# Hybrid RWKV and sliding-window attention layer with squared-ReLU feed-forward, prefill and decode

A Trainium2 kernel in Tile, and a series of changes to it. Each change is traced through the code, then its result is given.

The kernel runs one layer over 1,024 prefill tokens and 8 decode tokens, with the large fp32 projections split into high and low F32R parts and done as three matmuls per K tile, in `mm3` or, for `w_down`, in the last loop. For each of four token chunks it normalises, projects, runs the RWKV recurrence (`front`, `back`) and windowed attention (`attn`), and stores the mixed result in the DRAM tile `mixd`; the decode tokens go through `sample` and `decode` into `mixs`. `out_proj` then adds the residual, and a last loop computes the feed-forward network. The helper `run` advances Python generators in turn, so their `yield` points fix the code order of interleaved streams. Semaphores are generated from the tracked reads and writes, and a tag's slot passes on when every access to the earlier tile is done.

## The inputs

The reference program's inputs, by name, type and shape:

~~~text
x_prompt: float32 [1, 1024, 1024]
x_sample: float32 [8, 1, 1024]
state_wkv: float32 [1, 8, 8, 64, 64]
state_shift: float32 [1, 8, 1, 1696]
cache_k_win: float32 [1, 8, 128, 2, 64]
cache_v_win: float32 [1, 8, 128, 2, 64]
norm_mix_w: float32 [1, 1024]
w_in: float32 [1, 1024, 2464]
mu_shift: float32 [1, 1696]
w0: float32 [1, 512]
w_decay_up: float32 [1, 32, 512]
a0: float32 [1, 512]
w_a_up: float32 [1, 32, 512]
w_g_up: float32 [1, 96, 512]
k_k: float32 [1, 512]
k_a: float32 [1, 512]
r_k: float32 [1, 8, 64]
ln_x_w: float32 [1, 512]
ln_x_b: float32 [1, 512]
q_norm_w: float32 [1, 64]
k_norm_w: float32 [1, 64]
sinks: float32 [1, 8]
w_out: float32 [1, 1024, 1024]
norm_ffn_w: float32 [1, 1024]
w_ffn_up: float32 [1, 1024, 4096]
w_ffn_down: float32 [1, 4096, 1024]
~~~

## The kernel

This version passes the check below. Parts that the changes do not touch are left out, as marked.

~~~python
import math
from contextlib import ExitStack
import numpy as np
import concourse.bacc as bacc
import concourse.bass as bass
import concourse.tile as tile
from concourse import mybir
from concourse.bass_utils import run_bass_kernel_spmd
F32 = mybir.dt.float32
F32R = mybir.dt.float32r
ALU = mybir.AluOpType
AF = mybir.ActivationFunctionType
AX = mybir.AxisListType
MUL, ADD, SUB, MAX, POW = ALU.mult, ALU.add, ALU.subtract, ALU.max, ALU.pow
NT = 1032
NP = 1024
NS = 8
QS = [(0, 256), (256, 256), (512, 256), (768, 264)]
OC = [(0, 256), (256, 512), (768, 264)]
WR, WH, SM = 4, 3, 3
CW = math.exp(-0.5)
RMS_EPS = 1e-6
LNX_EPS = 64e-5
NEG = -1e30
CST = {}
def _consts():
    parts, off = [], 0
    def add(name, a):
        nonlocal off
        a = np.asarray(a, np.float32)
        b = np.zeros((128, a.shape[1]), np.float32)
        b[: a.shape[0]] = a
        CST[name] = (off, a.shape[1])
        parts.append(b)
        off += a.shape[1]
    i = np.arange(128)
# ... lines 37 to 63 left out
def _rope_tables():
    inv = (500000.0 ** (-np.arange(8) * 0.125)).astype(np.float32)
    pos = np.concatenate([np.arange(NP), np.full(NS, 2048)]).astype(np.float32)
    ang = (inv[:, None] * pos[None]).astype(np.float32).astype(np.float64)
    c = np.ones((128, NT), np.float32)
    s = np.zeros((128, NT), np.float32)
    for r in range(128):
        if r % 64 < 16:
            c[r] = np.cos(ang[r % 8])
            s[r] = np.sin(ang[r % 8])
    return np.stack([c, s], 1)
PF = {}
def layout(inp):
# ... lines 77 to 80 left out
    def tiles(w):
        K, F = w.shape
        return w.reshape(2, K // 256, 128, F // 128, 128).transpose(3, 0, 2, 1, 4)
# ... lines 84 to 86 left out
    for p in range(4):
        for b in range(3):
            order.append(w[:, 512 * b + 128 * p:512 * b + 128 * p + 128])
    order.append(w[:, 1696:])
    d["w_in"] = tiles(np.concatenate(order, 1))
    d["w_wl"] = w[:, 1536:1568].reshape(2, 4, 128, 32).transpose(0, 2, 1, 3)
# ... lines 93 to 96 left out
    def add(name, v, rows=128):
        v = v.reshape(-1, rows)
        b = np.ones((v.shape[0], 128), np.float32)
        b[:, :rows] = v
        PF[name] = sum(c.shape[0] for c in cols)
        cols.append(b)
    mu = g["mu_shift"][0]
    add("mu_wl", mu[1536:1568], 32)
# ... lines 105 to 116 left out
    d["sinks_s"] = np.tile(g["sinks"][0], 8)[:, None]
# ... lines 118 to 122 left out
    def bhx(v):
        return np.broadcast_to(v.reshape(v.shape[0], 8, 1, 64), (8, 8, 2, 64)).reshape(128, 64)
    def half(v):
        return np.broadcast_to(v.reshape(v.shape[0], 8, 2, 32), (8, 8, 2, 32)).reshape(128, 32)
    one = lambda n: g[n].reshape(1, 512)
    d["sp1"] = np.stack([bhx(mu[None, :512]), bhx(mu[None, 512:1024]), bhx(sh[:, :512]), bhx(sh[:, 512:1024]),
                         bhx(one("k_k")), bhx(one("k_a")), bhx(one("r_k")), bhx(one("a0"))], 1)
    d["sp2"] = np.stack([half(mu[None, 1024:1536]), half(sh[:, 1024:1536]), half(one("ln_x_w")), half(one("ln_x_b"))], 1)
    d["state"] = g["state_wkv"][0].reshape(128, 2048)
    d["ck_f"] = g["cache_k_win"][0].transpose(2, 3, 0, 1).reshape(128, 8, 128)
    d["cv_t"] = g["cache_v_win"][0].transpose(1, 0, 2, 3).reshape(128, 8, 128)
    d["ck"] = g["cache_k_win"][0].reshape(8, 128, 128)
    d["cv"] = g["cache_v_win"][0].reshape(8, 128, 128)
    d["cst"], d["x0"] = _consts()
    d["ropet"] = _rope_tables()
    return {k: np.ascontiguousarray(v, dtype=np.float32) for k, v in d.items()}
OUTS = {
# ... lines 140 to 143 left out
    "o_vwp": (128, 128),
    "o_wkvs": (128, 2048),
    "o_shs": (8, 1696),
    "o_kws": (8, 128, 128),
    "o_vws": (8, 128, 128),
}
def build(tc, A, stop=None):
    nc = tc.nc
    V, S, G, T, SP = nc.vector, nc.scalar, nc.gpsimd, nc.tensor, nc.sync
    PSUM = bass.MemoryType.PSUM
    es = ExitStack()
    def pool(name, side=None, space=None):
        kw = dict(reuse_waits="tile") if space is None else dict(space=space)
        if side:
            kw["side"] = side
        return tc.tile_pool(name=name, bufs=1, **kw)
    def act(out, in_, func=AF.Copy, **kw):
        S.activation(out=out, in_=in_, func=func, **kw)
    def tt(e, out, a, b, op):
        e.tensor_tensor(out=out, in0=a, in1=b, op=op)
    def ts(e, out, a, s1, op0, s2=None, op1=None):
        if op1 is None:
            e.tensor_scalar(out=out, in0=a, scalar1=s1, scalar2=None, op0=op0)
        else:
            e.tensor_scalar(out=out, in0=a, scalar1=s1, scalar2=s2, op0=op0, op1=op1)
    def stt(out, a, s, b, op0, op1):
        V.scalar_tensor_tensor(out=out, in0=a, scalar=s, in1=b, op0=op0, op1=op1)
    def mm(out, lhsT, rhs, start=True, stop=True):
        T.matmul(out, lhsT, rhs, start=start, stop=stop)
    def red(out, in_, op):
        V.tensor_reduce(out=out, in_=in_, op=op, axis=AX.X)
    def bc(ap, shape):
        return ap.to_broadcast(shape)
    PS = {}
    def psum_phase(name, bufs):
        if PS:
            PS["cm"].__exit__(None, None, None)
        cm = pool(name, space=PSUM)
        PS.update(cm=cm, p=cm.__enter__(), b=bufs)
    def pt(shape, tag, name):
        return PS["p"].tile(shape, F32, tag=tag, bufs=PS["b"][tag], name=name)
    def run(*streams):
        live = [(iter(gens), [], width) for gens, width in streams]
        while live:
            for st in list(live):
                src, active, width = st
                while len(active) < width:
                    g = next(src, None)
                    if g is None:
                        break
                    active.insert(0, g)
                for g in list(active):
                    if next(g, active) is active:
                        active.remove(g)
                if not active and len(active) < width:
                    g = next(src, None)
                    if g is None:
                        live.remove(st)
                    else:
                        active.append(g)
    const = es.enter_context(pool("const", "left"))
    dram = es.enter_context(pool("dram", space=bass.MemoryType.DRAM))
    wp = es.enter_context(pool("w", "left"))
    rwc = es.enter_context(pool("rwc", "right"))
    zone = ExitStack()
    hp = zone.enter_context(pool("h", "left"))
    ap_ = zone.enter_context(pool("attn", "left"))
    rws = ExitStack()
    xsp = [rws.enter_context(pool(f"xs{i}", "right")) for i in range(2)]
    rp = rws.enter_context(pool("rw", "right"))
    rf = rws.enter_context(pool("rwf", "right"))
    psum_phase("psA", {"d": 2, "e": 2, "a": 2, "c": 1, "y": 1})
    XT = {}
    def load_x(c):
        c0, n = QS[c]
        xt = hp.tile([128, 8, n], F32, tag="xt", bufs=1, name="xt")
        for k in range(0, 8, 2):
            SP.dma_start(xt[:, k:k + 2, :], A["xT"][:, k:k + 2, c0:c0 + n])
        XT[c] = xt
    load_x(0)
    ncst = sum(n for _, n in CST.values())
    cst = const.tile([128, ncst], F32, name="cst")
    SP.dma_start(cst, A["cst"])
    C = {k: cst[:, o:o + n] for k, (o, n) in CST.items()}
    ident = C["ident"]
    npf = PF["n"]
    pf = const.tile([128, npf], F32, name="pf")
    SP.dma_start(pf, A["pf"])
    def par(n, i=0):
        return pf[:, PF[n] + i:PF[n] + i + 1]
    pm = const.tile([128, 1], F32, name="pm")
    G.memset(pm, -0.5)
    mixd = dram.tile([128, 8, NT], F32, name="mixd")
    zscr = dram.tile([3, 8, 512], F32, name="zscr")
    lop = [0, 1, 1]
    def load_half(src, M=128):
        raw = wp.tile([128, 4, M], F32, tag="wr", bufs=WR, name="wraw")
        SP.dma_start(raw, src)
        hi = wp.tile([128, 4, M], F32R, tag="wh", bufs=WH, name="whi")
        act(hi, raw)
        lo = wp.tile([128, 4, M], F32R, tag="wl", bufs=WH, name="wlo")
        lop[0] += 1
        tt(G if lop[1] and lop[0] % 3 == 0 else V, lo, raw, hi.bitcast(F32), SUB)
        return hi, lo
    def mm3(ps, w, xh, xl):
        for k in range(8):
            hi, lo = w[k // 4]
            j = k % 4
            mm(ps, hi[:, j, :], xh[:, k, :], start=(k == 0), stop=False)
            mm(ps, hi[:, j, :], xl[:, k, :], start=False, stop=False)
            mm(ps, lo[:, j, :], xh[:, k, :], start=False, stop=(k == 7))
    def split(hi, lo, src, e=None):
        act(hi, src)
        tt(e or V, lo, src, hi.bitcast(F32), SUB)
    def rms_bcast(pl, ssq, n, name):
# ... lines 259 to 262 left out
        rs = pl.tile([128, 4], F32, tag="rs", bufs=2, name="rs_" + name)[:, :nb]
# ... lines 264 to 270 left out
    HH = [None, None]
    def hprep(c):
# ... lines 273 to 275 left out
        xt = XT[c]
        e = V if c == 0 else G
        ssq = hp.tile([128, 384], F32, tag="ssq", bufs=1, name="ssq")
        if n % 128:
            G.memset(ssq[:, n:384], 1.0)
        for k in range(8):
            if k == 0:
                act(ssq[:, :n], xt[:, k, :], AF.Square)
            else:
                sq = hp.tile([128, n], F32, tag="hf", bufs=3, name="sq")
                act(sq, xt[:, k, :], AF.Square)
                tt(e, ssq[:, :n], ssq[:, :n], sq, ADD)
        yield
        pb = rms_bcast(hp, ssq, n, f"m{c}")
        hi = hp.tile([128, 8, n], F32R, tag="hh", bufs=1, name="hh")
        lo = hp.tile([128, 8, n], F32R, tag="hl", bufs=1, name="hl")
        for k in range(8):
            hf = hp.tile([128, n], F32, tag="hf", bufs=3, name="hf")
            stt(hf, xt[:, k, :], par("norm_mix_w", k), pb, MUL, MUL)
            split(hi[:, k, :], lo[:, k, :], hf, G if k % 2 else V)
        HH[:] = [hi, lo]
        if c < 3:
            load_x(c + 1)
    def dense(src, M, c, consumer):
        n = QS[c][1]
        w = [load_half(src[i], M) for i in range(2)]
        ps = pt([M, n], "d", "ps_d")
        mm3(ps, w, *HH)
        r = consumer(c, n, ps)
        if r is not None:
            yield from r
        yield
    dv = rwc.tile([128, 14 + 4 * 6], F32, name="dv")
# ... lines 309 to 316 left out
    fp = rwc.tile([128, 4, 4], F32, name="fp")
    for j in range(2):
        for h in range(2):
            rows = slice(64 * h, 64 * h + 64)
            a, b = (18, 22) if j == h else (26, 26)
            V.tensor_copy(fp[rows, j, :], dv[rows, a:a + 4])
            V.tensor_copy(fp[rows, 2 + j, :], dv[rows, b:b + 4])
    fsc = lambda j, p: fp[:, j, p:p + 1]
    fof = lambda j, p: fp[:, 2 + j, p:p + 1]
    nkk, ha0 = [lambda p, o=o: dv[:, o + p:o + p + 1] for o in (14, 30)]
    wdec = rwc.tile([33, 512], F32, name="wdec")
    SP.dma_start(wdec, A["w_dec"])
    wga = rwc.tile([128, 512], F32, name="wga")
    SP.dma_start(wga, A["w_ga"])
    ssf = rwc.tile([128, 2, 8], F32, name="ssf")
    SP.dma_start(ssf, A["ssf"])
    ps9 = rwc.tile([128, 20, 9], F32, name="ps9")
    G.memset(ps9[:, 19, :], 0.0)
    mixs = rwc.tile([128, 8, 8], F32, name="mixs")
    pcol = rwc.tile([128, 14, 2], F32, name="pcol")
    qs = rwc.tile([128, 4, 8], F32, name="qs")
    qb = rwc.tile([128, 8, 8], F32, name="qb")
    G.memset(qb, 0.0)
    krs = rwc.tile([128, 8], F32, name="krs")
    sinks = rwc.tile([128, 8], F32, name="sinks")
    sinks_s = rwc.tile([64, 1], F32, name="sinks_s")
    SP.dma_start(sinks, A["sinks"])
    SP.dma_start(sinks_s, A["sinks_s"])
    def p9(i, P, rows, o):
        G.tensor_copy(ps9[:rows, i, 0:8], P[:rows, o:o + 8])
        G.tensor_copy(ps9[:rows, i, 8:9], P[:rows, o - 1:o])
    def shifted(rows, mui, dst_fn, i9):
        def consumer(c, n, ps):
            P = hp.tile([128, 1 + n], F32, tag="P", bufs=2, name="P")[:rows]
            act(P[:, 1:], ps)
            if c == 0:
                G.memset(P[:, 0:1], 0.0)
            else:
                G.tensor_copy(P[:, 0:1], pcol[:rows, mui, (c + 1) % 2:(c + 1) % 2 + 1])
            G.tensor_copy(pcol[:rows, mui, c % 2:c % 2 + 1], P[:, n:n + 1])
            a = hp.tile([128, n], F32, tag="Pa", bufs=1, name="Pa")[:rows]
            ts(G, a, P[:, 1:], dv[:rows, mui:mui + 1], MUL, 0.0, ADD)
            mu = pf[:rows, PF["mu_wl"] + mui:PF["mu_wl"] + mui + 1]
            dst_fn(c, n, P, a, mu)
            if c == 3:
                p9(i9, P, rows, n - 7)
        return consumer
    TW, GL, XQ = {}, {}, {}
    def lora(c):
        n = QS[c][1]
        tw = TW[c] = rwc.tile([33, n], F32, tag="tw", bufs=2, name="tw")
        gl = GL[c] = rwc.tile([128, n], F32, tag="gl", bufs=2, name="gl")
        G.memset(tw[32:33, :], 1.0)
        def dst(t, j, rows):
            def f(c, n, P, a, mu):
                m = min(n, 256)
                stt(t[:rows, :m], P[:, :m], mu, a[:, :m], MUL, ADD)
                if m < n:
                    stt(t[:rows, m:], ssf[:rows, j, :], mu, a[:, m:], MUL, ADD)
                if j == 0:
                    act(t[0:32, :], t[0:32, :], AF.Tanh)
                else:
                    act(t[0:96, :], t[0:96, :], AF.Tanh, scale=0.5)
                    ts(G, t[0:96, :], t[0:96, :], 0.5, MUL, 0.5, ADD)
            return f
        yield dense(A["w_wl"], 32, c, shifted(32, 0, dst(tw, 0, 32), 19))
        yield dense(A["w_in"][0], 128, c, shifted(128, 1, dst(gl, 1, 128), 18))
    def pair_tiles(c):
        yield from lora(c)
        xq = XQ[c] = xsp[c % 2].tile([128, 12, 256], F32, tag="xq", bufs=1, name="xq")
        for p in range(4):
            for j in range(3):
                def dst(c, n, P, a, mu, j=j, p=p):
                    stt(xq[:, 3 * p + j, :], P[:, 0:256], mu, a[:, 0:256], MUL, ADD)
                yield dense(A["w_in"][1 + 3 * p + j], 128, c, shifted(128, 2 + 4 * j + p, dst, 4 * j + p))
    def ctile(name, bufs=2):
        return ap_.tile([128, 264], F32, tag=name, bufs=bufs, name=name)
    def head_rs(sq, n, name):
# ... lines 395 to 398 left out
        rs = ap_.tile([128, 3, 2], F32, tag="hrs", bufs=2, name="hrs")
# ... lines 400 to 407 left out
    def bcast_rs(pb, rs, n):
        nb = (n + 127) // 128
        rep = ap_.tile([128, 3, 2, 64], F32, tag="rep", bufs=1, name="rep")
        V.tensor_copy(rep[:, :nb], bc(rs[:, :nb, :].unsqueeze(3), [128, nb, 2, 64]))
        for b in range(nb):
            w = min(128, n - 128 * b)
            mm(pb[:, 128 * b:128 * b + w], rep[:w, b].rearrange("p a b -> p (a b)"), ident[:w, :w])
    RT = {}
    def rope(out, xin, c, n):
        t1 = ctile("t1", 1)
        tt(G, t1[:, :n], xin, RT[c][:, 0, :n], MUL)
        ps = pt([128, n], "e", "ps_rope")
        mm(ps, C["rope"], xin)
        tt(V, out, ps, RT[c][:, 1, :n], MUL)
        tt(V, out, out, t1[:, :n], ADD)
    KR, KS, VT, QT = {}, {}, {}, {}
    def kcons(c, n, ps):
        c0 = QS[c][0]
        RT[c] = hp.tile([128, 2, n], F32, tag="ropet", bufs=1, name="ropet")
        SP.dma_start(RT[c], A["ropet"][:, :, c0:c0 + n])
        sq, kw = ctile("qsq"), ctile("qw")
        act(sq[:, :n], ps, AF.Square)
        act(kw[:, :n], ps)
        if c == 3:
            p9(16, kw, 128, 256)
        kr = KR[c] = ap_.tile([128, 128 + n], F32, tag="kr", bufs=2, name="kr")
        ks = KS[c] = ap_.tile([128, 384], F32, tag="ks", bufs=2, name="ks")
        if c:
            G.tensor_copy(kr[:, 0:128], KR[c - 1][:, 256:384])
            G.tensor_copy(ks[:, 0:128], KS[c - 1][:, 256:384])
        yield
        rs = head_rs(sq, n, "krs")
        yield
        pb = pt([128, n], "e", "pb_k")
        bcast_rs(pb, rs, n)
        stt(kw[:, :n], kw[:, :n], par("k_w"), pb, MUL, MUL)
        yield
        rope(kr[:, 128:128 + n], kw[:, :n], c, n)
        act(ks[64:128, 128:384], kr[0:64, 128:384])
        act(ks[0:64, 128:384], kr[64:128, 128:384])
        if c == 3:
            G.tensor_copy(krs, kr[:, 384:392])
    def vcons(c, n, ps):
        vw = ctile("qw")
        act(vw[:, :n], ps)
        if c == 3:
            p9(17, vw, 128, 256)
        vt = VT[c] = ap_.tile([128, 2, 128], F32, tag="vt", bufs=3, name="vt")
        yield
        pv = pt([128, 2, 128], "e", "ps_v")
        for b in range(2):
            T.transpose(pv[:, b, :], vw[:, 128 * b:128 * b + 128], ident)
        V.tensor_copy(vt, pv)
    def qcons(qt):
        def consumer(c, n, ps):
            qr = ap_.tile([128, n], F32, tag=f"qr{qt}", bufs=1, name="qr")
            rs8 = ap_.tile([128, 2, 2], F32, tag=f"rs8{qt}", bufs=1, name="rs8")
            QT[qt] = qr, rs8
            sq, qw = ctile("qsq"), ctile("qw")
            act(sq[:, :n], ps, AF.Square)
# ... lines 468 to 472 left out
            if c == 3:
                yield
                rep = ap_.tile([128, 2, 64], F32, tag="reps", bufs=1, name="reps")
                V.tensor_copy(rep[:8], bc(rs[:8, 2, :].unsqueeze(2), [8, 2, 64]))
                pb = pt([128, 8], "e", "pb_q")
                mm(pb, rep[:8].rearrange("p a b -> p (a b)"), ident[:8, :8])
                tt(V, qs[:, qt, :], qr[:, 256:264], pb, MUL)
                for x in range(2):
                    o = 64 * (qt // 2)
                    G.tensor_copy(qb[o:o + 64, :, 2 * qt + x], qs[64 * x:64 * x + 64, qt, :])
        return consumer
    def kvq_tiles(c):
        yield dense(A["w_in"][17], 128, c, kcons)
        yield dense(A["w_in"][18], 128, c, vcons)
        for qt in range(4):
            yield dense(A["w_in"][13 + qt], 128, c, qcons(qt))
    def attn(c, qt):
        qr, rs8 = QT[qt]
        kv = qt // 2
        st = ap_.tile([128, 6, 2, 2], F32, tag="st", bufs=3, name="st")
        sms = []
        for x in range(2):
            src = (KR if x == kv else KS)[c]
            ps = pt([128, 2, 256], "e", "ps_s")
            for j in range(2):
                o = 128 if c == 0 and j == 0 else 0
                mm(ps[:, j, o:], qr[64 * x:64 * x + 64, 128 * j:128 * j + 128],
                   src[64 * x:64 * x + 64, 128 * j + o:128 * j + 256])
            sm = ap_.tile([128, 2, 256], F32, tag="sm", bufs=SM, name="sm")
            if c == 0:
                G.memset(sm[:, 0, :128], NEG)
                tt(V, sm[:, 0, 128:], ps[:, 0, 128:], C["amask"][:, 128:], ADD)
                tt(V, sm[:, 1, :], ps[:, 1, :], C["amask"], ADD)
            else:
                tt(V, sm, ps, bc(C["amask"].unsqueeze(1), [128, 2, 256]), ADD)
            red(st[:, 0, x, :], sm, MAX)
            sms.append(sm)
        yield
        sk = bc(sinks[:, 2 * qt:2 * qt + 2].unsqueeze(2), [128, 2, 2])
        r8 = rs8.rearrange("p n x -> p x n")
        tt(V, st[:, 0], st[:, 0], r8, MUL)
        tt(V, st[:, 0], st[:, 0], sk, MAX)
        ts(V, st[:, 1], st[:, 0], -1.0, MUL)
        tt(V, st[:, 2], sk, st[:, 0], SUB)
        act(st[:, 3], st[:, 2], AF.Exp)
        for x in range(2):
            for j in range(2):
                act(sms[x][:, j, :], sms[x][:, j, :], AF.Exp, scale=rs8[:, j, x:x + 1],
                    bias=st[:, 1, x, j:j + 1], accum_out=st[:, 4, x, j:j + 1])
        tt(V, st[:, 4], st[:, 4], st[:, 3], ADD)
        V.reciprocal(out=st[:, 5], in_=st[:, 4])
        for x in range(2):
            for j in range(2):
                ts(V, sms[x][:, j, :], sms[x][:, j, :], st[:, 5, x, j:j + 1], MUL)
        pTs = []
        for x in range(2):
            yield
            pp = pt([128, 2, 2, 128], "e", "ps_pt")
            pT = ap_.tile([128, 2, 2, 128], F32, tag="pT", bufs=2, name="pT")
# ... lines 532 to 551 left out
        ot = ap_.tile([128, 256], F32, tag="ot", bufs=1, name="ot")
        V.tensor_copy(ot, po.rearrange("p j t -> p (j t)"))
        SP.dma_start(mixd[:, 4 + qt, 256 * c:256 * c + 256], ot)
    FT = {"t": ([128, 512], 2), "ff": ([128, 2, 512], 1), "E1": ([128, 2, 4, 65], 1), "E2": ([128, 2, 4, 65], 1),
          "bk": ([128, 2, 4, 2, 64], 1), "Ms": ([128, 32, 32], 1), "Xs": ([128, 8, 32], 1), "xt": ([128, 8, 32], 1)}
    BT = {"T11": ([128, 8, 32], 1), "Z1": ([128, 8, 32], 1), "R0": ([128, 2, 64], 2), "Hs": ([128, 2, 64], 2),
          "ym": ([128, 3, 8], 1), "ty": ([128, 512], 2)}
    def ft(tag, name=None):
        pl, (sh, b) = (rf, FT[tag]) if tag in FT else (rp, BT[tag])
        return pl.tile(sh, F32, tag=tag, bufs=b, name=name or tag)
    def rtile(shape, tag):
        return rp.tile(shape, F32, tag=tag, bufs=1, name=tag)
    sets, Hst, hcur = [], [], [0, 0]
    def new_sets():
        for i in range(2):
            e = dict(AT=rtile([128, 2, 2, 4, 128], f"AT{i}"), BK=rtile([128, 2, 4, 128], f"BK{i}"),
                     UV=rtile([128, 2, 4, 2, 64], f"UV{i}"), ar=rtile([128, 2, 4, 2, 64], f"ar{i}"),
                     X=rtile([128, 2, 4, 64], f"X{i}"), bv=rtile([128, 2, 256], f"bv{i}"),
                     sc=rtile([128, 2, 5], f"sc{i}"), rs2=rtile([128, 2, 4], f"rs2{i}"),
                     ms=dram.tile([2, 2, 2, 4, 32, 32], F32, name=f"ms{i}"),
                     xd=dram.tile([2, 8, 4, 2, 2, 4, 32], F32, name=f"xd{i}"))
            G.memset(e["X"], 0.0)
            sets.append(e)
            Hst.append([rtile([128, 2, 64], f"H{i}_{j}") for j in range(2)])
# ... lines 576 to 578 left out
    def front(d):
# ... lines 580 to 583 left out
        U = [(u, p0 + u, slice(128 * (p0 + u), 128 * (p0 + u) + 128)) for u in range(2)]
# ... lines 585 to 657 left out
        BK, UV = e["BK"], e["UV"]
# ... lines 659 to 695 left out
    def back(d):
        q, dd = d // 2, d % 2
        p0 = 2 * dd
        e = sets[dd]
        sc, ar, rs2, bv, AT, BK, UV, X = [e[k] for k in ("sc", "ar", "rs2", "bv", "AT", "BK", "UV", "X")]
        t0 = 256 * q
        T11 = ft("T11")
        for h in range(2):
            V.transpose(out=T11[64 - 64 * h:96 - 64 * h], in_=X[64 * h:64 * h + 32, :, :, 0:32].rearrange("s u c t -> s (u c) t"))
        pZ = pt([128, 8, 32], "c", "pZ")
        for h in range(2):
            o = slice(64 - 64 * h, 96 - 64 * h)
            for i in range(8):
                mm(pZ[64 * h + 32:64 * h + 64, i, :], AT[o, h, i // 4, i % 4, 32:64], T11[o, i, :])
        Z1 = ft("Z1")
        for h in range(2):
            o = slice(64 * h + 32, 64 * h + 64)
            act(Z1[o], pZ[o])
        yield
        pX = pt([128, 2, 4, 32], "c", "pX")
        for h in range(2):
            o = slice(64 * h + 32, 64 * h + 64)
            for i in range(8):
                mm(pX[64 * h:64 * h + 32, i // 4, i % 4, :], Z1[o, i, :], X[o, i // 4, i % 4, 32:64])
        for h in range(2):
            act(X[64 * h:64 * h + 32, :, :, 32:64], pX[64 * h:64 * h + 32])
        H = Hst[dd][hcur[dd] % 2]
        if q == 0:
            G.memset(H, 0.0)
        else:
            for u in range(2):
                ts(V, H[:, u], H[:, u], sc[:, u, 4:5], MUL)
        yield
        py = pt([128, 2, 2, 2, 64], "y", "py")
        for c in range(4):
# ... lines 731 to 763 left out
            H = Hn
# ... lines 765 to 769 left out
        ym = ft("ym")
        g8 = lambda t: t.rearrange("p (g i) -> p g i", g=8)
        red(ym[:, 0, :], py8, ADD)
        ts(V, ym[:, 0, :], ym[:, 0, :], 1.0 / 64, MUL)
# ... lines 774 to 776 left out
        act(ysq, yc, AF.Square)
        red(ym[:, 1, :], ysq, ADD)
        ts(V, ym[:, 1, :], ym[:, 1, :], 1.0 / 64, MUL, LNX_EPS, ADD)
        tt(G, ym[:, 2, :], ym[:, 1, :], bc(pm, [128, 8]), POW)
        tt(V, yc, yc, bc(ym[:, 2, :].unsqueeze(2), [128, 8, 64]), MUL)
        yield
        pyT = pt([128, 2, 2, 128], "c", "pyT")
        for u in range(2):
            for b in range(2):
                i = 4 * u + 2 * b
                T.transpose(pyT[:, u, b, :], yc[:, i:i + 2, :].rearrange("p h i -> p (h i)"), ident)
        o1 = ft("ty", "o1").rearrange("p (u t) -> p u t", u=2)
        b4 = lambda t: t.rearrange("p (b e t) -> p b e t", b=2, e=2)
        for u in range(2):
            lw = par("ln_x_w", p0 + u)
            stt(o1[0:64, u], pyT[0:64, u].rearrange("p b t -> p (b t)"), lw[0:64], bv[0:64, u], MUL, ADD)
            for e_ in range(2):
                stt(b4(o1[:, u])[64:128, :, e_], pyT[64:128, u, :, 64 - 64 * e_:128 - 64 * e_], lw[64:128],
                    b4(bv[:, u])[64:128, :, e_], MUL, ADD)
        yield
        pg = pt([128, 2, 256], "c", "pg")
        for u in range(2):
            p = p0 + u
            mm(pg[:, u], wga[0:96, 128 * p:128 * p + 128], GL[q][0:96, 0:256])
        for u in range(2):
            stt(o1[:, u], o1[:, u], par("ln_x_b", p0 + u), pg[:, u], ADD, MUL)
        SP.dma_start(mixd[:, p0:p0 + 2, t0:t0 + 256], o1)
    def rwkv(q):
        run(([front(2 * q)], 1))
        run(([front(2 * q + 1)], 1), ([back(2 * q)], 1))
        run(([back(2 * q + 1)], 1))
    def tails():
        SP.dma_start(A["o_kws"][:, 0:127, :], A["ck"][:, 1:128, :])
        SP.dma_start(A["o_vws"][:, 0:127, :], A["cv"][:, 1:128, :])
        SP.dma_start(A["o_vwp"], VT[3][:, 1, :])
        kwt = rwc.tile([128, 2, 128], F32, name="kwt")
        ps = pt([128, 2, 128], "e", "ps_kw")
        T.transpose(ps[:, 0, :], KR[3][:, 256:384], ident)
        T.transpose(ps[:8, 1, :], krs, ident)
        V.tensor_copy(kwt[:, 0, :], ps[:, 0, :])
        V.tensor_copy(kwt[:8, 1, :], ps[:8, 1, :])
        SP.dma_start(A["o_kwp"], kwt[:, 0, :])
        SP.dma_start(A["o_kws"][:, 127, :], kwt[:8, 1, :])
        yield
    def decode(sp):
        kc = sp.tile([128, 8, 128], F32, tag="big", bufs=2, name="kc")
        vc = sp.tile([128, 8, 128], F32, tag="big", bufs=2, name="vc")
        SP.dma_start(kc[:, :, 0:127], A["ck_f"][:, :, 1:128])
        SP.dma_start(vc[0:127, :, :], A["cv_t"][1:128, :, :])
        G.tensor_copy(kc[:, :, 127], krs)
        ps = pt([9, 2, 128], "e", "ps_t9kv")
        for j in range(2):
            mm(ps[:, j, :], ps9[:, 16 + j, :], ident)
        kv9 = sp.tile([9, 2, 128], F32, name="kv9")
        V.tensor_copy(kv9, ps)
        SP.dma_start(A["o_vws"][:, 127, :], kv9[0:8, 1, :])
        vd = dram.tile([8, 128], F32, name="vd")
        SP.dma_start(vd, kv9[0:8, 1, :])
        SP.dma_start(vc[127:128, :, :], vd.unsqueeze(0))
        pss = pt([128, 64], "e", "ps_ss")
        for b in range(8):
            mm(pss[:, 8 * b:8 * b + 8], kc[:, b, :], qb[:, b, :])
        ss = sp.tile([128, 64], F32, name="ss")
        V.tensor_copy(ss, pss)
        psT = pt([64, 128], "e", "ps_sT")
        T.transpose(psT, ss, ident)
        sst = sp.tile([64, 8], F32, name="sst")
        red(sst[:, 0:1], psT, MAX)
        ts(V, sst[:, 0:1], sst[:, 0:1], 0.125, MUL)
        tt(V, sst[:, 0:1], sst[:, 0:1], sinks_s, MAX)
        ts(V, sst[:, 1:2], sst[:, 0:1], -1.0, MUL)
        tt(V, sst[:, 2:3], sinks_s, sst[:, 0:1], SUB)
        act(sst[:, 3:4], sst[:, 2:3], AF.Exp)
        sp_ = sp.tile([64, 128], F32, name="sp_")
        act(sp_, psT, AF.Exp, scale=0.125, bias=sst[:, 1:2], accum_out=sst[:, 4:5])
        tt(V, sst[:, 4:5], sst[:, 4:5], sst[:, 3:4], ADD)
        V.reciprocal(out=sst[:, 5:6], in_=sst[:, 4:5])
        ts(V, sp_, sp_, sst[:, 5:6], MUL)
        psP = pt([128, 64], "e", "ps_sP")
        T.transpose(psP, sp_, ident[:64, :64])
        spT = sp.tile([128, 64], F32, name="spT")
        V.tensor_copy(spT, psP)
        pso = pt([128, 8, 8], "e", "ps_so")
        for b in range(8):
            mm(pso[:, b, :], vc[:, b, :], spT[:, 8 * b:8 * b + 8])
        for kv in range(2):
            for x in range(2):
                V.tensor_copy(mixs[64 * x:64 * x + 64, 4 + 2 * kv:6 + 2 * kv, :],
                              pso[64 * kv:64 * kv + 64, :, 4 * kv + x:4 * kv + 4:2].rearrange("p b q -> p q b"))
        yield
    def sample(sp):
        tw, gl = TW[3], GL[3]
        s1 = sp.tile([128, 8, 64], F32, name="s1")
        SP.dma_start(s1, A["sp1"])
        s2 = sp.tile([128, 4, 32], F32, name="s2")
        SP.dma_start(s2, A["sp2"])
        pd = dram.tile([3, 8, 512], F32, name="pd")
        for j in (0, 1, 2, 4):
            p9t = sp.tile([9, 4, 128], F32, tag="p9t", bufs=1, name="p9t")
            i0 = 0 if j < 4 else 2
            ps = pt([9, 4, 128], "e", "ps_9")
            for i in range(i0, 4):
                mm(ps[:, i, :], ps9[:, 4 * j + i, :], ident)
            V.tensor_copy(p9t[:, i0:4, :], ps[:, i0:4, :])
            if j < 4:
                segs = [(0, 4, 0, 128, 512 * j)]
                SP.dma_start(pd[j], p9t[0:8].rearrange("b i f -> b (i f)"))
            else:
                segs = [(3, 1, 0, 32, 1536), (2, 1, 96, 128, 1568), (2, 1, 0, 96, 1600)]
            for i, n, a, b, o in segs:
                w = (b - a) * n
                SP.dma_start(A["o_shs"][:, o:o + w], p9t[0:8, i:i + n, a:b])
                SP.dma_start(A["o_shp"][:, o:o + w], p9t[8:9, i:i + n, a:b])
            yield
        sl = slice(256, 264)
        for j, (l, r) in enumerate([(tw[0:33, sl], wdec), (gl[96:128, sl], wga[96:128, :]), (gl[0:96, sl], wga[0:96, :])]):
            zt = sp.tile([9, 512], F32, tag="p9t", bufs=1, name="zt")[0:8]
# ... lines 894 to 898 left out
        def rep(src, name):
            t = sp.tile([128, 64], F32, name=name)
            SP.dma_start(t, bc(src.rearrange("b (h f) -> (b h) f", f=64).unsqueeze(1), [64, 2, 64]))
            return t
        def hlf(src, name):
            t = sp.tile([128, 32], F32, name=name)
            SP.dma_start(t, src.rearrange("b (g f) -> (b g) f", f=32))
            return t
        r, k, z, a = rep(pd[0], "s_r"), rep(pd[1], "s_k"), rep(zscr[0], "s_z"), rep(zscr[1], "s_a")
        v, g = hlf(pd[2], "s_v"), hlf(zscr[2], "s_g")
        W = G
        def mixin(x, mu, prev):
            tt(W, prev, prev, x, SUB)
            tt(W, prev, prev, mu, MUL)
            tt(W, x, x, prev, ADD)
# ... lines 914 to 923 left out
        kk = sp.tile([128, 64], F32, name="s_kk")
        tt(W, kk, k, s1[:, 4, :], MUL)
        q2 = sp.tile([128, 64], F32, name="s_q2")
        tt(W, q2, kk, kk, MUL)
        sc = sp.tile([128, 8], F32, name="s_sc")
# ... lines 929 to 932 left out
        kn = sp.tile([128, 64], F32, name="s_kn")
# ... lines 934 to 937 left out
        bvec = sp.tile([128, 64], F32, name="s_b")
# ... lines 939 to 943 left out
        yield
        sa = sp.tile([128, 32], F32, name="s_sa")
        y = sp.tile([128, 32], F32, name="s_y")
        IB = 4
        ov = lambda t: bc(t.unsqueeze(1), [128, IB, 64])
        oi = lambda t: bc(t.unsqueeze(2), [128, IB, 64])
        for hf in range(4):
            St = sp2.tile([128, 8, 64], F32, tag="st", bufs=2, name="St")
            SP.dma_start(St.rearrange("p i j -> p (i j)"), A["state"][:, 512 * hf:512 * hf + 512])
            for i in range(0, 8, IB):
                sl_ = slice(8 * hf + i, 8 * hf + i + IB)
                t3 = lambda: sp.tile([128, IB, 64], F32, tag="t3", bufs=3, name="s_t3")
                w1, w2, w3, w4 = t3(), t3(), t3(), t3()
                Sb = St[:, i:i + IB, :]
                tt(W, w1, Sb, ov(kk), MUL)
                red(sa[:, sl_], w1, ADD)
                tt(W, Sb, Sb, ov(z), MUL)
                tt(W, w2, oi(sa[:, sl_]), ov(bvec), MUL)
                tt(W, Sb, Sb, w2, ADD)
                tt(W, w3, oi(v[:, sl_]), ov(kn), MUL)
                tt(W, Sb, Sb, w3, ADD)
                tt(V, w4, Sb, ov(r), MUL)
                red(y[:, sl_], w4, ADD)
                yield
            SP.dma_start(A["o_wkvs"][:, 512 * hf:512 * hf + 512], St.rearrange("p i j -> p (i j)"))
        red(sc[:, 2:3], y, ADD)
        ps = pt([128, 1], "e", "ps_m")
        mm(ps, C["pair2"], sc[:, 2:3])
        ts(V, sc[:, 3:4], ps, 1.0 / 64, MUL)
        ts(V, y, y, sc[:, 3:4], SUB)
        y2 = sp.tile([128, 32], F32, name="s_y2")
        tt(V, y2, y, y, MUL)
        red(sc[:, 4:5], y2, ADD)
        yield
        ps = pt([128, 1], "e", "ps_v2")
        mm(ps, C["pair2"], sc[:, 4:5])
        ts(V, sc[:, 5:6], ps, 1.0 / 64, MUL, LNX_EPS, ADD)
        tt(G, sc[:, 5:6], sc[:, 5:6], pm, POW)
        stt(y, y, sc[:, 5:6], s2[:, 2, :], MUL, MUL)
        tt(V, y, y, s2[:, 3, :], ADD)
        stt(y, v, sc[:, 1:2], y, MUL, ADD)
        tt(V, y, y, g, MUL)
        yield
        ps = pt([32, 128], "e", "ps_ys")
        T.transpose(ps, y, ident)
        pv = ps.rearrange("i (b k h x) -> i b k h x", b=8, k=4, h=2)
        for h in range(2):
            for x in range(2):
                o = 64 * h + 32 * x
                V.tensor_copy(mixs[o:o + 32, 0:4, :], pv[:, :, :, h, x].rearrange("i b k -> i k b"))
    def rw_tiles(c):
        yield hprep(c)
        yield from pair_tiles(c)
    run((rw_tiles(0), 1))
    new_sets()
    at = lambda c: (attn(c, qt) for qt in range(4))
    for c in range(4):
        rwkv(c)
        run((kvq_tiles(c), 3))
        if c < 3:
            run((rw_tiles(c + 1), 1), (at(c), 1))
    run((list(at(3)) + [tails()], 1))
    zone.close()
    rws.close()
    bm = es.enter_context(pool("bm", "left"))
    ap2 = [es.enter_context(pool(f"act{c}", "left")) for c in range(3)]
    sps = ExitStack()
    sp = sps.enter_context(pool("smp", "right"))
    sp2 = sps.enter_context(pool("dec", "right"))
    def mr_t(n, name):
        return bm.tile([128, 512], F32, tag="mr", bufs=3, name=name)[:, :n]
    ah, al, x1 = [], [], []
    for c, (c0, n) in enumerate(OC):
        ah.append(ap2[c].tile([128, 8, n], F32R, name=f"ah{c}"))
        al.append(ap2[c].tile([128, 8, n], F32R, name=f"al{c}"))
        x1.append(ap2[c].tile([128, 8, n], F32, name=f"x1_{c}"))
    def out_proj(c):
        c0, n = OC[c]
        mh, ml = ah[c], al[c]
        for k in range(8):
            mr = mr_t(n, "mr")
            m = min(n, NP - c0)
            SP.dma_start(mr[:, :m], mixd[:, k, c0:c0 + m])
            if m < n:
                G.tensor_copy(mr[:, m:], mixs[:, k, :])
            split(mh[:, k, :], ml[:, k, :], mr)
        xc = x1[c]
        SP.dma_start(xc, A["xT"][:, :, c0:c0 + n])
        ssq = bm.tile([128, 512], F32, tag="ssq", bufs=1, name="ssq2")
        if n % 128:
            G.memset(ssq[:, n:384], 1.0)
        yield
        for m in range(8):
            w = [load_half(A["w_out"][m, i]) for i in range(2)]
            ps = pt([128, n], "d", "ps_d")
            mm3(ps, w, mh, ml)
            tt(V, xc[:, m, :], ps, xc[:, m, :], ADD)
            if m == 0:
                act(ssq[:, :n], xc[:, m, :], AF.Square)
            else:
                s_ = bm.tile([128, 512], F32, tag="sqt", bufs=1, name="sqt")[:, :n]
                act(s_, xc[:, m, :], AF.Square)
                tt(V, ssq[:, :n], ssq[:, :n], s_, ADD)
            yield
        pb = rms_bcast(bm, ssq, n, f"f{c}")
        for k in range(8):
            hf = mr_t(n, "hf2")
            stt(hf, xc[:, k, :], par("norm_ffn_w", k), pb, MUL, MUL)
            split(ah[c][:, k, :], al[c][:, k, :], hf)
    run(([out_proj(0), out_proj(1)], 1), ([sample(sp), decode(sp2)], 1))
    sps.close()
    lop[1] = 0
    if stop == "mix":
        for kt in range(8):
            SP.dma_start(A["o_y"][:, kt, 0:NP], mixd[:, kt, 0:NP])
        SP.dma_start(A["o_y"][:, :, NP:NT], mixs)
        PS["cm"].__exit__(None, None, None)
        es.close()
        return
    psum_phase("psC", {"d": 6, "e": 2})
    run(([out_proj(2)], 1))
    up = es.enter_context(pool("ffn", "right"))
    for g in range(8):
        us = []
        for f in range(4):
            w = [load_half(A["w_up"][4 * g + f, i]) for i in range(2)]
            uh = up.tile([128, NT], F32R, tag="uh", bufs=5, name="uh")
            ul = up.tile([128, NT], F32R, tag="ul", bufs=5, name="ul")
            for c, (c0, n) in enumerate(OC):
                ps = pt([128, n], "d", "ps_u")
                mm3(ps, w, ah[c], al[c])
                r_ = up.tile([128, 512], F32, tag="r", bufs=2, name="r_")[:, :n]
                act(r_, ps, AF.Relu)
                u_ = up.tile([128, 512], F32, tag="u", bufs=2, name="u_")[:, :n]
                stt(u_, ps, 0.0, r_, MAX, MUL)
                split(uh[:, c0:c0 + n], ul[:, c0:c0 + n], u_)
            us.append((uh, ul))
        for m in range(8):
            hi, lo = load_half(A["w_down"][g, m])
            for c, (c0, n) in enumerate(OC):
                ps = pt([128, n], "d", "ps_dn")
                for f in range(4):
# ... lines 1086 to 1088 left out
                    mm(ps, lo[:, f, :], uh[:, c0:c0 + n], start=False, stop=(f == 3))
                tt(V, x1[c][:, m, :], ps, x1[c][:, m, :], ADD)
                if g == 7:
                    SP.dma_start(A["o_y"][:, m, c0:c0 + n], x1[c][:, m, :])
    PS["cm"].__exit__(None, None, None)
    es.close()
def make(arrays, stop=None):
    nc = bacc.Bacc("TRN2", target_bir_lowering=False, num_devices=1)
    A = {}
    for n, a in arrays.items():
        A[n] = nc.dram_tensor("in_" + n, a.shape, F32, kind="ExternalInput").ap()
    for n, s in OUTS.items():
        A[n] = nc.dram_tensor(n, s, F32, kind="ExternalOutput").ap()
    with tile.TileContext(nc, schedule_with_timeline_sim=True) as tc:
        build(tc, A, stop)
    return nc
def collect(r):
    y = r["o_y"].transpose(2, 1, 0).reshape(NT, 1024)
    wp = r["o_wkvp"].reshape(1, 1, 8, 64, 64).transpose(0, 1, 2, 4, 3)
    outs = (
# ... lines 1109 to 1113 left out
        r["o_vwp"].reshape(1, 1, 128, 2, 64),
        r["o_wkvs"].reshape(1, 8, 8, 64, 64),
        r["o_shs"].reshape(1, 8, 1, 1696),
        r["o_kws"].reshape(1, 8, 128, 2, 64),
# ... lines 1118 to 1120 left out
def kernel(**inputs):
    arrays = layout(inputs)
    nc = make(arrays)
    res = run_bass_kernel_spmd(nc, [{"in_" + n: a for n, a in arrays.items()}], core_ids=[0])
    return collect(res.results[0])
~~~

## The check

Each version is built for the chip and then run in the instruction-level simulator with its race detector on. The run must end, and the outputs must be finite and agree with the reference within bounds. A version can fail by a data race (a PSUM bank conflict among them), a semaphore race, a deadlock, NaN or inf, wrong values, a read of memory that it has not written, or a refusal by the build. The simulator fills memory that was never written with NaN and refuses most reads of bytes that still belong to an earlier tile. Tile gives a tile its slot at its first write; tiles of one tag take their slots in the order in which the code first writes them, while other ready work may be reordered; a deadlock over slots is found when the kernel is built.

## Change 1, to the kernel above

~~~diff
--- before.py
+++ after.py
@@ -947,11 +947,11 @@
         IB = 4
         ov = lambda t: bc(t.unsqueeze(1), [128, IB, 64])
         oi = lambda t: bc(t.unsqueeze(2), [128, IB, 64])
-        for hf in range(4):
-            St = sp2.tile([128, 8, 64], F32, tag="st", bufs=2, name="St")
-            SP.dma_start(St.rearrange("p i j -> p (i j)"), A["state"][:, 512 * hf:512 * hf + 512])
-            for i in range(0, 8, IB):
-                sl_ = slice(8 * hf + i, 8 * hf + i + IB)
+        for hf in range(2):
+            St = sp.tile([128, 16, 64], F32, tag="big", bufs=2, name="St")
+            SP.dma_start(St.rearrange("p i j -> p (i j)"), A["state"][:, 1024 * hf:1024 * hf + 1024])
+            for i in range(0, 16, IB):
+                sl_ = slice(16 * hf + i, 16 * hf + i + IB)
                 t3 = lambda: sp.tile([128, IB, 64], F32, tag="t3", bufs=3, name="s_t3")
                 w1, w2, w3, w4 = t3(), t3(), t3(), t3()
                 Sb = St[:, i:i + IB, :]
@@ -965,9 +965,9 @@
                 tt(V, w4, Sb, ov(r), MUL)
                 red(y[:, sl_], w4, ADD)
                 yield
-            SP.dma_start(A["o_wkvs"][:, 512 * hf:512 * hf + 512], St.rearrange("p i j -> p (i j)"))
+            SP.dma_start(A["o_wkvs"][:, 1024 * hf:1024 * hf + 1024], St.rearrange("p i j -> p (i j)"))
         red(sc[:, 2:3], y, ADD)
-        ps = pt([128, 1], "e", "ps_m")
+        ps = pt([128, 1], "d", "ps_m")
         mm(ps, C["pair2"], sc[:, 2:3])
         ts(V, sc[:, 3:4], ps, 1.0 / 64, MUL)
         ts(V, y, y, sc[:, 3:4], SUB)
@@ -975,7 +975,7 @@
         tt(V, y2, y, y, MUL)
         red(sc[:, 4:5], y2, ADD)
         yield
-        ps = pt([128, 1], "e", "ps_v2")
+        ps = pt([128, 1], "d", "ps_v2")
         mm(ps, C["pair2"], sc[:, 4:5])
         ts(V, sc[:, 5:6], ps, 1.0 / 64, MUL, LNX_EPS, ADD)
         tt(G, sc[:, 5:6], sc[:, 5:6], pm, POW)
@@ -984,7 +984,7 @@
         stt(y, v, sc[:, 1:2], y, MUL, ADD)
         tt(V, y, y, g, MUL)
         yield
-        ps = pt([32, 128], "e", "ps_ys")
+        ps = pt([32, 128], "d", "ps_ys")
         T.transpose(ps, y, ident)
         pv = ps.rearrange("i (b k h x) -> i b k h x", b=8, k=4, h=2)
         for h in range(2):
~~~

The change moves St from the sp2 tag "st" to two double-size tiles under sp's tag "big", and moves ps_m, ps_v2 and ps_ys from PSUM tag "e" to "d". Two things are to be checked: whether the enlarged smp pool fits in SBUF beside dec, bm and the act pools, and whether those three tiles and out_proj's ps_d can share the "d" slots without a circular wait.

`St` is now `[128, 16, 64]` F32, 4,096 bytes per partition, in two slots. `smp` grows by 8,192 bytes and `dec` loses two "st" slots of 2,048, a net 4,096. The printed tiles of `smp` come to 18,592 bytes and those of `dec` to 10,272, in sum 28,864. After `sps.close()` the pool `ffn` opens on the same side, beside the same `const`, `w`, `rwc`, `bm` and act pools. It takes ten tiles of 4,128 bytes and four of 2,048, which is 49,472, so the space exists.

In "d", each `ps_d` takes 24 matmuls from `mm3` and is read by `tt(V, xc[:, m, :], ps, xc[:, m, :], ADD)` before the next `yield`. `ps_m` and `ps_v2` are each read by the `ts` that follows their matmul, and `ps_ys` by four copies into `mixs`.

So no printed "d" tile still has a read to come, in code order, when the next is first written. None of those reads needs a later "d" tile, and `sample` takes no data from `out_proj`. Every wait for a "d" slot points backwards and ends.

Verdict: it passes the check.

Result: the version passed the check.

## Change 2, to the kernel above

This one passes the check and is taken as given; a later change starts from it.

~~~diff
--- before.py
+++ after.py
@@ -212,7 +212,7 @@
     xsp = [rws.enter_context(pool(f"xs{i}", "right")) for i in range(2)]
     rp = rws.enter_context(pool("rw", "right"))
     rf = rws.enter_context(pool("rwf", "right"))
-    psum_phase("psA", {"d": 2, "e": 2, "a": 2, "c": 1, "y": 1})
+    psum_phase("psA", {"d": 2, "e": 1, "a": 2, "z": 1, "c": 1, "y": 1})
     XT = {}
     def load_x(c):
         c0, n = QS[c]
@@ -702,7 +702,7 @@
         T11 = ft("T11")
         for h in range(2):
             V.transpose(out=T11[64 - 64 * h:96 - 64 * h], in_=X[64 * h:64 * h + 32, :, :, 0:32].rearrange("s u c t -> s (u c) t"))
-        pZ = pt([128, 8, 32], "c", "pZ")
+        pZ = pt([128, 8, 32], "z", "pZ")
         for h in range(2):
             o = slice(64 - 64 * h, 96 - 64 * h)
             for i in range(8):
@@ -712,7 +712,7 @@
             o = slice(64 * h + 32, 64 * h + 64)
             act(Z1[o], pZ[o])
         yield
-        pX = pt([128, 2, 4, 32], "c", "pX")
+        pX = pt([128, 2, 4, 32], "z", "pX")
         for h in range(2):
             o = slice(64 * h + 32, 64 * h + 64)
             for i in range(8):
@@ -780,7 +780,7 @@
         tt(G, ym[:, 2, :], ym[:, 1, :], bc(pm, [128, 8]), POW)
         tt(V, yc, yc, bc(ym[:, 2, :].unsqueeze(2), [128, 8, 64]), MUL)
         yield
-        pyT = pt([128, 2, 2, 128], "c", "pyT")
+        pyT = pt([128, 2, 2, 128], "z", "pyT")
         for u in range(2):
             for b in range(2):
                 i = 4 * u + 2 * b
@@ -794,7 +794,7 @@
                 stt(b4(o1[:, u])[64:128, :, e_], pyT[64:128, u, :, 64 - 64 * e_:128 - 64 * e_], lw[64:128],
                     b4(bv[:, u])[64:128, :, e_], MUL, ADD)
         yield
-        pg = pt([128, 2, 256], "c", "pg")
+        pg = pt([128, 2, 256], "z", "pg")
         for u in range(2):
             p = p0 + u
             mm(pg[:, u], wga[0:96, 128 * p:128 * p + 128], GL[q][0:96, 0:256])
~~~

## Change 3, on top of change 2

~~~diff
--- before.py
+++ after.py
@@ -16,7 +16,7 @@
 NP = 1024
 NS = 8
 QS = [(0, 256), (256, 256), (512, 256), (768, 264)]
-OC = [(0, 256), (256, 512), (768, 264)]
+OC = [(0, 512), (512, 256), (768, 264)]
 WR, WH, SM = 4, 3, 3
 CW = math.exp(-0.5)
 RMS_EPS = 1e-6
@@ -209,7 +209,7 @@
     hp = zone.enter_context(pool("h", "left"))
     ap_ = zone.enter_context(pool("attn", "left"))
     rws = ExitStack()
-    xsp = [rws.enter_context(pool(f"xs{i}", "right")) for i in range(2)]
+    xsp = rws.enter_context(pool("xs", "right"))
     rp = rws.enter_context(pool("rw", "right"))
     rf = rws.enter_context(pool("rwf", "right"))
     psum_phase("psA", {"d": 2, "e": 1, "a": 2, "z": 1, "c": 1, "y": 1})
@@ -383,7 +383,7 @@
         yield dense(A["w_in"][0], 128, c, shifted(128, 1, dst(gl, 1, 128), 18))
     def pair_tiles(c):
         yield from lora(c)
-        xq = XQ[c] = xsp[c % 2].tile([128, 12, 256], F32, tag="xq", bufs=1, name="xq")
+        xq = XQ[c] = xsp.tile([128, 12, 256], F32, tag="xq", bufs=2, name="xq")
         for p in range(4):
             for j in range(3):
                 def dst(c, n, P, a, mu, j=j, p=p):
@@ -423,7 +423,7 @@
     KR, KS, VT, QT = {}, {}, {}, {}
     def kcons(c, n, ps):
         c0 = QS[c][0]
-        RT[c] = hp.tile([128, 2, n], F32, tag="ropet", bufs=1, name="ropet")
+        RT[c] = ap_.tile([128, 2, n], F32, tag="ropet", bufs=1, name="ropet")
         SP.dma_start(RT[c], A["ropet"][:, :, c0:c0 + n])
         sq, kw = ctile("qsq"), ctile("qw")
         act(sq[:, :n], ps, AF.Square)
@@ -805,11 +805,11 @@
         run(([front(2 * q)], 1))
         run(([front(2 * q + 1)], 1), ([back(2 * q)], 1))
         run(([back(2 * q + 1)], 1))
-    def tails():
+    def tails(sp):
         SP.dma_start(A["o_kws"][:, 0:127, :], A["ck"][:, 1:128, :])
         SP.dma_start(A["o_vws"][:, 0:127, :], A["cv"][:, 1:128, :])
         SP.dma_start(A["o_vwp"], VT[3][:, 1, :])
-        kwt = rwc.tile([128, 2, 128], F32, name="kwt")
+        kwt = sp.tile([128, 2, 128], F32, tag="p9t", bufs=1, name="kwt")
         ps = pt([128, 2, 128], "e", "ps_kw")
         T.transpose(ps[:, 0, :], KR[3][:, 256:384], ident)
         T.transpose(ps[:8, 1, :], krs, ident)
@@ -817,7 +817,6 @@
         V.tensor_copy(kwt[:8, 1, :], ps[:8, 1, :])
         SP.dma_start(A["o_kwp"], kwt[:, 0, :])
         SP.dma_start(A["o_kws"][:, 127, :], kwt[:8, 1, :])
-        yield
     def decode(sp):
         kc = sp.tile([128, 8, 128], F32, tag="big", bufs=2, name="kc")
         vc = sp.tile([128, 8, 128], F32, tag="big", bufs=2, name="vc")
@@ -863,7 +862,6 @@
             for x in range(2):
                 V.tensor_copy(mixs[64 * x:64 * x + 64, 4 + 2 * kv:6 + 2 * kv, :],
                               pso[64 * kv:64 * kv + 64, :, 4 * kv + x:4 * kv + 4:2].rearrange("p b q -> p q b"))
-        yield
     def sample(sp):
         tw, gl = TW[3], GL[3]
         s1 = sp.tile([128, 8, 64], F32, name="s1")
@@ -947,11 +945,11 @@
         IB = 4
         ov = lambda t: bc(t.unsqueeze(1), [128, IB, 64])
         oi = lambda t: bc(t.unsqueeze(2), [128, IB, 64])
-        for hf in range(4):
-            St = sp2.tile([128, 8, 64], F32, tag="st", bufs=2, name="St")
-            SP.dma_start(St.rearrange("p i j -> p (i j)"), A["state"][:, 512 * hf:512 * hf + 512])
-            for i in range(0, 8, IB):
-                sl_ = slice(8 * hf + i, 8 * hf + i + IB)
+        for hf in range(2):
+            St = sp.tile([128, 16, 64], F32, tag="big", bufs=2, name="St")
+            SP.dma_start(St.rearrange("p i j -> p (i j)"), A["state"][:, 1024 * hf:1024 * hf + 1024])
+            for i in range(0, 16, IB):
+                sl_ = slice(16 * hf + i, 16 * hf + i + IB)
                 t3 = lambda: sp.tile([128, IB, 64], F32, tag="t3", bufs=3, name="s_t3")
                 w1, w2, w3, w4 = t3(), t3(), t3(), t3()
                 Sb = St[:, i:i + IB, :]
@@ -965,7 +963,7 @@
                 tt(V, w4, Sb, ov(r), MUL)
                 red(y[:, sl_], w4, ADD)
                 yield
-            SP.dma_start(A["o_wkvs"][:, 512 * hf:512 * hf + 512], St.rearrange("p i j -> p (i j)"))
+            SP.dma_start(A["o_wkvs"][:, 1024 * hf:1024 * hf + 1024], St.rearrange("p i j -> p (i j)"))
         red(sc[:, 2:3], y, ADD)
         ps = pt([128, 1], "e", "ps_m")
         mm(ps, C["pair2"], sc[:, 2:3])
@@ -996,27 +994,31 @@
         yield from pair_tiles(c)
     run((rw_tiles(0), 1))
     new_sets()
-    at = lambda c: (attn(c, qt) for qt in range(4))
     for c in range(4):
         rwkv(c)
         run((kvq_tiles(c), 3))
+        at = (attn(c, qt) for qt in range(4))
         if c < 3:
-            run((rw_tiles(c + 1), 1), (at(c), 1))
-    run((list(at(3)) + [tails()], 1))
+            run((rw_tiles(c + 1), 1), (at, 1))
+        else:
+            run((at, 1))
+    zt_ = ExitStack()
+    sp = zt_.enter_context(pool("tl", "left"))
+    tails(sp)
+    zt_.close()
     zone.close()
     rws.close()
     bm = es.enter_context(pool("bm", "left"))
-    ap2 = [es.enter_context(pool(f"act{c}", "left")) for c in range(3)]
+    ap2 = es.enter_context(pool("act", "left"))
     sps = ExitStack()
     sp = sps.enter_context(pool("smp", "right"))
-    sp2 = sps.enter_context(pool("dec", "right"))
     def mr_t(n, name):
         return bm.tile([128, 512], F32, tag="mr", bufs=3, name=name)[:, :n]
     ah, al, x1 = [], [], []
     for c, (c0, n) in enumerate(OC):
-        ah.append(ap2[c].tile([128, 8, n], F32R, name=f"ah{c}"))
-        al.append(ap2[c].tile([128, 8, n], F32R, name=f"al{c}"))
-        x1.append(ap2[c].tile([128, 8, n], F32, name=f"x1_{c}"))
+        ah.append(ap2.tile([128, 8, n], F32R, name=f"ah{c}"))
+        al.append(ap2.tile([128, 8, n], F32R, name=f"al{c}"))
+        x1.append(ap2.tile([128, 8, n], F32, name=f"x1_{c}"))
     def out_proj(c):
         c0, n = OC[c]
         mh, ml = ah[c], al[c]
@@ -1050,7 +1052,8 @@
             hf = mr_t(n, "hf2")
             stt(hf, xc[:, k, :], par("norm_ffn_w", k), pb, MUL, MUL)
             split(ah[c][:, k, :], al[c][:, k, :], hf)
-    run(([out_proj(0), out_proj(1)], 1), ([sample(sp), decode(sp2)], 1))
+    decode(sp)
+    run(([out_proj(0), out_proj(1)], 1), ([sample(sp)], 1))
     sps.close()
     lop[1] = 0
     if stop == "mix":
~~~

The change reorders OC, merges the xs and act pools, moves ropet, kwt and St to other pools, and calls tails and decode directly with their yields removed. Two things are to be checked: whether the bare calls tails(sp) and decode(sp) emit their whole bodies, and whether kc and vc have had their last reads in code order before St takes the two "big" slots.

Both bodies are printed whole, and the diff removes the only `yield` in each. `tails` and `decode` are therefore plain functions, and a bare call executes every line. `tails(sp)` runs while `zone` is open, so `KR[3]` and `VT[3]` still exist, and its `kwt` lives in `tl`, closed afterwards. `decode(sp)` ends with four copies into `mixs[..., 4 + 2 * kv:6 + 2 * kv, :]`, which fill groups 4 to 7. With the new `OC`, `out_proj(0)` and `out_proj(1)` have m = n and leave `mixs` alone; only `out_proj(2)`, emitted after that `run`, copies it.

Tag "big" in `smp` has two slots. `kc` and `vc` are `[128, 8, 128]` and `St` is `[128, 16, 64]`, 4,096 bytes each. The last reads of `kc` are the eight matmuls into `pss`, and those of `vc` the eight into `pso`. All sixteen are emitted inside `decode`, before the first line of `sample`, and need nothing from `sample`. The two `St` loads, hf = 0 and 1, are the third and fourth "big" tiles; for its slot each waits only on accesses earlier in the code.

Verdict: it passes the check.

Result: the version passed the check.

## Change 4, on top of change 3

~~~diff
--- before.py
+++ after.py
@@ -999,9 +999,9 @@
         run((kvq_tiles(c), 3))
         at = (attn(c, qt) for qt in range(4))
         if c < 3:
-            run((rw_tiles(c + 1), 1), (at, 1))
+            run((rw_tiles(c + 1), 1), (at, 2))
         else:
-            run((at, 1))
+            run((at, 2))
     zt_ = ExitStack()
     sp = zt_.enter_context(pool("tl", "left"))
     tails(sp)
~~~

The change raises the width of the at stream from 1 to 2 in both run calls, so that two attn generators advance in turn. Two things are to be checked: whether the sm tiles held at once by the active generators never exceed the SM = 3 slots, and whether each "e" tile in attn is read before the other generator first writes one into the single "e" slot.

`active.insert(0, g)` puts the generator of qt = 1 ahead of qt = 0. Each one writes two `sm` tiles before its first `yield`, and the later `AF.Exp` and `ts` lines work on them in place. No printed line before the next `yield` reads the normalised weights, so their consumer stands in the loop that opens `pp`. After two `sm` tiles of qt = 1 and one of qt = 0, all three slots are held. The second `sm` of qt = 0, first written by `G.memset(sm[:, 0, :128], NEG)` at c = 0, finds none.

The matmuls of that pass have already filled its `ps_s`, which holds the only "e" slot. It is released after the two `tt` lines that read it, and both write the `sm` tile that has no slot.

The circle closes: the fourth `sm` waits for an earlier one; that one waits for `pp`; `pp` is a later "e" tile and waits for `ps_s`; `ps_s` waits for the fourth `sm`. Running `AF.Exp` and `ts` early frees neither tag. The second changed `run`, at c = 3, also needs four `sm` tiles, but c = 0 comes first.

Verdict: it deadlocks.

Result: the version deadlocked.

~~~text
DeadlockException: Deadlock detected!
Tile sm_2118 (needed by I-2119, InstMemset from kernel.py::503) is waiting for a slot of tag 'sm' (without tag= or offset=, a tile's tag is its name) of pool 'attn' (bufs=3); all of that tag's slots are held by sm_2093, sm_2101, sm_2110.
Tile xt_2166 (needed by I-2167, InstDMACopy from kernel.py::221) is waiting for a slot of tag 'xt' (without tag= or offset=, a tile's tag is its name) of pool 'h' (bufs=1); all of that tag's slots are held by xt_197.
Tile tw_6427 (needed by I-6429, InstMemset from kernel.py::369) is waiting for a slot of tag 'tw' (without tag= or offset=, a tile's tag is its name) of pool 'rwc' (bufs=2); all of that tag's slots are held by tw_2171, tw_4300.
[cut]
~~~
